# A change to a kernel

A Trainium2 kernel in Tile. Each change is traced through the code before it is run; then its result is given, and at the end why.

## The inputs

From the reference program:

~~~python
D_MODEL = 1024
BATCH = 1
SEQ = 512
DEPTH = 1
MEM_LEN = 256
D_MIX = D_MODEL
HEAD_DIM = 64
SG_WIDTH = D_MIX // 2
SG_GROUPS = SG_WIDTH // HEAD_DIM
SG_CHUNK = 128
NSA_WIDTH = D_MIX - SG_WIDTH
NSA_HEADS = NSA_WIDTH // HEAD_DIM
NSA_KV_HEADS = 2
NSA_GROUP = NSA_HEADS // NSA_KV_HEADS
KV_WIDTH = NSA_KV_HEADS * HEAD_DIM
N_BRANCH = 3
CMP_BLOCK = 32
CMP_STRIDE = 16
CMP_HIDDEN = 256
SLC_BLOCK = 64
SLC_TOPK = 16
WINDOW = 512
Q_BLOCK = 128
FORCE_SCORE = 1e4
IN_COLS = 2 * SG_WIDTH + NSA_WIDTH + 6 * KV_WIDTH + NSA_HEADS * N_BRANCH
MEM_HEADS = 4
MEM_HEAD_DIM = 128
D_FF = 4 * D_MODEL
EPS = 1e-6
DEPTH_2 = 2
GRID_W = 64
CTX_LEN = 256
D_FF_2 = ((8 * D_MODEL // 3 + 255) // 256) * 256
HALF_STEP = 0.5
N_MOD = 9
RMS_EPS = 1e-6
NEG_INF = -1e30
CONV_CH = D_MODEL // 4
CONV_K = 3
POOL_CH = D_MODEL // 4
POOL_WINDOWS = (2, 4, 8, 16)
POOL_GROUP = POOL_CH // 4
NA_HEAD_DIM = 64
NA_CH = D_MODEL // 2
NA_HEADS = NA_CH // NA_HEAD_DIM
NA_KH_MAX = 8
NA_KW = 16
NA_QC = 16
def setup_inputs(seed=0):
    out = dict(first_inputs(seed))
    for name, value in second_inputs(seed + 1).items():
        if name != "x":
            out[name + "_2"] = value
    return out
def setup_inputs(seed=0):
    import zlib
    import numpy as np
    out = dict(_drawn_inputs(seed))
    spreads = {}
    factors = {'sg_ln_g': 3.793,
     'sg_ln_b': 8.0,
     'q_norm_g': 5.044,
     'k_norm_g': 4.7,
     'cmp_b1': 4.897,
     'cmp_b2': 2.968,
     'norm_mem_g': 8.0,
     'mem_kv_norm_g': 8.0,
     'mem_q_norm_g': 8.0,
     'mem_k_norm_g': 8.0,
     'ctx_2': 4.169,
     'b_mod_2': 6.71,
     'norm_g_2': 8.0,
     'pool_scale_2': 26.133,
     'rpb_2': 64.0,
     'final_g_2': 8.18}
    for name, (base, spread) in spreads.items():
        noise = np.random.default_rng([zlib.crc32(name.encode()), seed]).standard_normal(out[name].shape)
        drawn = base * np.exp(spread * noise) if base else spread * noise
        out[name] = __import__('jax').numpy.asarray(drawn.astype(out[name].dtype))
    for name, factor in factors.items():
        out[name] = (out[name] * factor).astype(out[name].dtype)
    return out
~~~

## The kernel

This version passes the check below. Parts that the changes do not touch are left out, as marked.

~~~python
from contextlib import ExitStack
import numpy as np
import concourse.bass as bass
import concourse.tile as tile
from concourse import mybir
F32 = mybir.dt.float32
F32R = mybir.dt.float32r
BF16 = mybir.dt.bfloat16
I32 = mybir.dt.int32
AF = mybir.ActivationFunctionType
OP = mybir.AluOpType
AX = mybir.AxisListType.X
T = 512
TC = 256
EPS = 1e-6
NEG = -1e30
GROUPS2 = [4, 4, 4, 4, 3, 3]
GROUPS1 = [4] * 8
# ... lines 19 to 25 stand in the diff
        self.arrays = {}
        self.parts = {}
        self.size = {}
        self.pieces = {}
    def add(self, flat, keyed):
        for key, a in keyed:
            p, nk, nc = a.shape
            pos = self.size.get(flat, 0)
            self.pieces[key] = (flat, pos, nk, nc)
            self.parts.setdefault(flat, []).append(np.ascontiguousarray(a).reshape(-1))
            self.size[flat] = pos + a.size
    def done(self):
        for flat, parts in self.parts.items():
            self.arrays[flat] = np.concatenate(parts)
        self.parts = {}
def fm(w, key):
    nk = w.shape[0] // 128
# ... lines 43 to 45 left out
    nk = w.shape[0] // 128
# ... lines 47 to 61 left out
def constants():
    p = np.arange(128)
    ident = np.eye(128, dtype=np.float32)
    tri = np.where(p[None, :] > p[:, None], np.float32(NEG), np.float32(0))
    t = np.arange(T)
    n = np.arange(31)
    cmp = np.where(n[None, :] * 16 + 31 <= t[:, None], np.float32(0), np.float32(NEG))
    cmp = cmp.reshape(4, 128, 31).transpose(1, 0, 2).reshape(128, 124)
    diag = np.kron(np.eye(2, dtype=np.float32), np.full((64, 64), 1 / 64, np.float32))
    half = np.kron(np.eye(2, dtype=np.float32), np.ones((64, 1), np.float32))
    ones = np.ones((128, 1), np.float32)
    inv = np.stack([np.repeat([1 / WINDOWS[2 * i], 1 / WINDOWS[2 * i + 1]], 64) for i in range(2)], 1)
    edge = np.ones((128, 2, 16), np.float32)
    for i in range(2):
        for h in range(2):
            w = WINDOWS[2 * i + h]
            left, right = w // 2, w - 1 - w // 2
# ... lines 79 to 85 stand in the diff
        at[k] = (off, a.shape[1])
        off += a.shape[1]
    return at, np.concatenate([a.astype(np.float32) for a in parts.values()], axis=1)
# ... lines 89 to 106 left out
    at, off = {}, 0
    for k, v in vec.items():
        at[k] = (off, v.shape[1])
        off += v.shape[1]
    a["vecs"] = np.concatenate(list(vec.values()), axis=1)
    rows = np.concatenate([i["sg_ln_g"][0], i["sg_ln_b"][0], i["cmp_b2"][0, 1]])
# ... lines 113 to 123 left out
    wm = i["w_mod_2"].reshape(2, 4, 2, 128, 36, 256).transpose(0, 4, 1, 3, 2, 5)
# ... lines 125 to 128 left out
    tiles = np.full((2, 3, 128, 8, 256), np.float32(NEG), np.float32)
# ... lines 130 to 133 left out
        kc, kr = key // 8, key % 8
# ... lines 135 to 142 left out
    a["bias"] = tiles
# ... lines 144 to 176 left out
class Body:
    def __init__(self, ctx, tc, d, out, pk, at, order):
        self.ctx, self.tc, self.nc, self.d, self.out, self.pk, self.at = ctx, tc, tc.nc, d, out, pk, at
        enter = ctx.enter_context
        self.const = enter(tc.tile_pool(name="const", bufs=1))
        self.base = enter(tc.tile_pool(name="base", bufs=1))
        self.wp = enter(tc.tile_pool(name="wp", bufs=3))
        self.tp = enter(tc.tile_pool(name="tp", bufs=5))
        self.sp = enter(tc.tile_pool(name="sp", bufs=14))
        self.pp = enter(tc.tile_pool(name="pp", bufs=5, space=bass.MemoryType.PSUM))
        self.order = order
        self.used = []
        self.dmas = 0
        self.raws = {}
        self.split = []
# ... lines 192 to 198 stand in the diff
            try:
                self.owed -= next(self.queue[0])
            except StopIteration:
                self.queue.pop(0)
        self.owed = min(self.owed, 0.0)
    def finish(self, gen):
        while gen in self.queue:
            try:
                next(self.queue[0])
            except StopIteration:
                self.queue.pop(0)
    def after(self, n, fn):
        self.late.append([n, fn])
# ... lines 212 to 217 left out
    def flush(self):
        while self.late:
            self.late.pop(0)[1]()
    def mm(self):
        return self.pp.tile([128, 512], F32, tag="mm", name="mm")
# ... lines 223 to 231 stand in the diff
        return self.sp.tile([128, 16], F32, tag="kp", name="kp", bufs=8)[:, :n]
    def v(self, key, j=0, n=None):
        off, w = self.at[key]
        return self.vecs[:, off + j:off + j + (w - j if n is None else n)]
    def load_const(self):
# ... lines 237 to 265 stand in the diff
            n = len(self.split)
            _, _, nk, nc = self.pk.pieces[order[n]]
            raw = self.raws.pop(n)
            hi = self.wp.tile([128, 1120], F32R, tag="whi", name="whi")[:, :nk * nc]
            lo = self.wp.tile([128, 1120], F32R, tag="wlo", name="wlo")[:, :nk * nc]
            self.nc.scalar.copy(hi, raw)
            self.nc.vector.tensor_tensor(lo, raw, hi.bitcast(F32), op=OP.subtract)
            self.split.append((hi.rearrange("p (k n) -> p k n", k=nk), lo.rearrange("p (k n) -> p k n", k=nk)))
    def get(self, key):
        i = len(self.used)
        self.used.append(key)
        if self.order is None:
            _, _, nk, nc = self.pk.pieces[key]
            w = [self.wp.tile([128, 1120], F32R, tag=t, name=t)[:, :nk * nc] for t in ("whi", "wlo")]
# ... lines 280 to 287 left out
        self.split[i] = None
# ... lines 289 to 291 left out
        nk = wh.shape[1]
# ... lines 293 to 302 left out
        nk = wh.shape[1]
# ... lines 304 to 310 left out
    def split_to(self, hi, lo, src, pool=False):
        self.nc.scalar.copy(hi, src)
        (self.nc.gpsimd if pool else self.nc.vector).tensor_tensor(lo, src, hi.bitcast(F32), op=OP.subtract)
# ... lines 314 to 317 left out
        for _ in range(3):
# ... lines 319 to 336 left out
        nb = n // 128
        p = self.aux()
        for b in range(nb):
            self.nc.tensor.matmul(p[:, b:b + 1], ss[:, b * 128:(b + 1) * 128], self.c("ones"), start=True, stop=True)
        return self.rstd(p[:, :nb], nb, 1.0 / dim)
    def spread(self, y, nb, p=None, j0=0, step=1):
# ... lines 343 to 369 left out
        for _ in it:
            self.fill(b / 4)
    def new_h(self, c=False):
        n, s = (TC, "c") if c else (T, "")
        return (self.base.tile([128, 8, n], F32R, tag="hh" + s, name="hh"),
                self.base.tile([128, 8, n], F32R, tag="hl" + s, name="hl"))
    def wmod_setup(self):
        nc = self.nc
        self.mod = self.const.tile([128, 2, 2, 72], F32, name="mod")
        self.sc = self.const.tile([128, 2, 8], F32, name="silu_c")
# ... lines 380 to 402 stand in the diff
            for s in range(ns):
                c = self.sc[:, s, 2 * q + k:2 * q + k + 1]
                if q == 0 and k == 0:
                    nc.vector.tensor_scalar(acc[s], w[:, k], c, None, op0=OP.mult)
                else:
# ... lines 408 to 414 stand in the diff
            for h in range(2):
                nc.tensor.matmul(p[:, 2 * s + h:2 * s + h + 1], acc[s][:, h * 128:(h + 1) * 128], self.c("ones"),
                                 start=True, stop=True)
        for s in range(ns):
            nc.vector.tensor_tensor(self.mod[:, l, s, 2 * j:2 * j + 2], p[:, 2 * s:2 * s + 2],
                                    self.v("bmod", l * 72 + 2 * j, 2), op=OP.add)
# ... lines 421 to 449 left out
    def block1(self):
        nc, d, base, tc = self.nc, self.d, self.base, self.tc
        x = base.tile([128, 8, T], F32, tag="x", name="x")
        ss = self.new_ss(T)
        for k in range(8):
# ... lines 455 to 461 stand in the diff
            self.sq_add(ss, x[:, k], k == 0)
        self.wmod_setup()
        hh, hl = self.new_h()
        self.norm_now(0, 0, x, T, ss, self.v("mix_g"), None, hh, hl)
        with tc.tile_pool(name="b1", bufs=1) as self.b1:
            with tc.tile_pool(name="mix1", bufs=1) as mp:
                k_t = mp.tile([128, 2, T], F32, name="k_t")
                v2 = mp.tile([128, 4, 256], F32, name="v2")
                q_t = mp.tile([128, 4, T], F32, name="q_t")
                gates = mp.tile([128, 4, 24], F32, name="gates")
                kc = mp.tile([128, 32], F32, name="kc")
                vc = mp.tile([32, 2, 64], F32, name="vc")
                w2 = mp.tile([128, 2, 2, 64], F32, name="cw2")
                pos = mp.tile([128, 2, 16], F32, name="cpos")
                rows = mp.tile([128, 1088], F32, name="rows")
# ... lines 477 to 552 left out
        hh, hl = self.new_h()
        self.norm_now(FILL_A, FILL_B, x, T, ss, self.v("ffn_g"), None, hh, hl)
        self.ffn1(hh, hl)
    def project_k(self, hh, hl, k_t, gg):
        nc = self.nc
        st = self.aux()
# ... lines 559 to 565 stand in the diff
                nc.tensor.matmul(st[:, (i * 4 + b) * 2:(i * 4 + b) * 2 + 2], sq[:, b * 128:(b + 1) * 128], self.c("half"),
                                 start=True, stop=True)
        y = self.rstd(st[:, :16], 16, 1.0 / 64)
        for i in range(2):
            p = self.mm()
            for b in range(4):
                for h in range(2):
                    j = (i * 4 + b) * 2 + h
                    nc.tensor.matmul(p[64 * h:64 * h + 64, b * 128:(b + 1) * 128], y[:, j:j + 1].to_broadcast([128, 64]),
                                     self.ident, start=True, stop=True)
            nc.vector.scalar_tensor_tensor(k_t[:, i], k_t[:, i], gg[:, 1 + i:2 + i], p, op0=OP.mult, op1=OP.mult)
    def project_q(self, hh, hl, q_t, st_q):
        nc = self.nc
        st = self.aux()
# ... lines 580 to 586 stand in the diff
                j = b * 8 + 2 * g
                nc.tensor.matmul(st[:, j:j + 2], sq[:, b * 128:(b + 1) * 128], self.c("half"), start=True, stop=True)
        nc.vector.tensor_copy(st_q, self.rstd(st[:, :32], 32, 1.0 / 64))
    def project_vg(self, hh, hl, v2, gates):
        nc = self.nc
        ps = [self.mm() for _ in range(4)]
        for half in range(2):
# ... lines 594 to 601 left out
    def compress(self, ksp, w2, kc, vc, rows, gg):
        nc = self.nc
        for i in range(2):
            ps = [self.aux(), self.aux()]
            for q in range(4):
                w1 = self.fc(F32)
                nc.sync.dma_start(w1, self.d["cw1"][i, q])
                for mt in range(2):
                    for j in range(4):
                        nc.tensor.matmul(ps[mt][:, :63], w1[:, j, mt * 128:(mt + 1) * 128], ksp[i][:, 4 * q + j],
# ... lines 612 to 621 stand in the diff
                for h in range(2):
                    for mt in range(2):
                        nc.tensor.matmul(o[64 * h:64 * h + 64, :31], w2[:, i, mt], ht[mt][:, 31 * h:31 * h + 31],
                                         start=mt == 0, stop=mt == 1)
                t = self.small(31)
                nc.vector.tensor_scalar(t, o[:, :31], self.v("cb2"), None, op0=OP.add)
                sq = self.small(31)
# ... lines 629 to 635 stand in the diff
                for h in range(2):
                    for mt in range(2):
                        nc.tensor.matmul(o[:31, 64 * h:64 * h + 64], ht[mt][:, 31 * h:31 * h + 31], w2[:, i, mt],
                                         start=mt == 0, stop=mt == 1)
                    nc.vector.tensor_tensor(vc[:31, h], o[:31, 64 * h:64 * h + 64], rows[:31, 1024:1088], op=OP.add)
    def layer_norm(self, vv, rows):
# ... lines 642 to 652 left out
    def spatial(self, u, vv, sgw, mh, ml):
# ... lines 654 to 662 left out
        for b in range(4):
            sq = self.t2()
# ... lines 665 to 668 left out
        for b in range(4):
            self.to_fm(u[:, b], y[:, b:b + 1], 0, b, self.v("out_g", 0, 4), mh, ml)
            yield 1500
        self.x = self.base.tile([128, 8, T], F32, tag="x", name="x")
# ... lines 673 to 682 stand in the diff
            nc.tensor.transpose(p[:, k * 128:(k + 1) * 128], t[:, k * 128:(k + 1) * 128], self.ident)
        bs = slice(b * 128, (b + 1) * 128)
        if g is None:
            s = p.rearrange("p (k n) -> p k n", k=4)
            nc.scalar.copy(mh[:, k0:k0 + 4, bs], s)
            nc.vector.tensor_tensor(ml[:, k0:k0 + 4, bs], s, mh[:, k0:k0 + 4, bs].bitcast(F32), op=OP.subtract)
            return
        for k in range(4):
            s = p[:, k * 128:(k + 1) * 128]
            nc.scalar.activation(mh[:, k0 + k, bs], s, AF.Copy, scale=g[:, k:k + 1])
            nc.vector.scalar_tensor_tensor(ml[:, k0 + k, bs], s, g[:, k:k + 1], mh[:, k0 + k, bs].bitcast(F32),
                                           op0=OP.mult, op1=OP.subtract)
    def nsa(self, q_t, k_t, v2, gates, kc, vc, st_q, mh, ml):
# ... lines 696 to 699 left out
        P, PT, st = {}, {}, {}
        cur = {}
        def cmp_a(un):
            b, h = un[:2]
            hs = slice(64 * h, 64 * h + 64)
            bs = slice(b * 128, (b + 1) * 128)
            p = self.mm()
# ... lines 707 to 714 stand in the diff
            nc.vector.tensor_scalar(m, m, -1e25, None, op0=OP.max)
            nc.vector.tensor_tensor(s, s, m.unsqueeze(2).to_broadcast([128, 4, 31]), op=OP.subtract)
            r = st_q[:, b * 8 + h:b * 8 + 8:2]
            nc.vector.tensor_tensor(s, s, r.unsqueeze(2).to_broadcast([128, 4, 31]), op=OP.mult)
            nc.scalar.activation(s, s, AF.Exp)
            sm = self.keep(4)
# ... lines 721 to 736 left out
                cur["O"] = self.base.tile([128, T], F32, tag="o", name="o", bufs=2)
# ... lines 738 to 742 left out
            nc.vector.tensor_tensor(cur["O"][:, 256 * h:256 * h + 256].rearrange("p (g n) -> p g n", g=4),
                                    o[:, :256].rearrange("p (g n) -> p g n", g=4),
                                    w.unsqueeze(2).to_broadcast([128, 4, 64]), op=OP.mult)
# ... lines 746 to 762 left out
        def bb(un):
# ... lines 764 to 767 left out
            t = self.mm()[:, :n]
# ... lines 769 to 775 stand in the diff
            if br == 2:
# ... lines 777 to 785 left out
            if br == 1 and g == 3:
# ... lines 787 to 789 left out
                for i in range(2):
# ... lines 791 to 793 left out
                    nc.vector.tensor_tensor(t, po[:, 256 * i:256 * i + 256].rearrange("p (g n) -> p g n", g=4),
                                            wi.unsqueeze(2).to_broadcast([128, 4, 64]), op=OP.mult)
                    nc.vector.tensor_tensor(oh, oh, t, op=OP.add)
                if h == 1:
                    O = cur["O"]
                    ss = self.small(1)
                    sq = self.t2()
# ... lines 801 to 807 stand in the diff
        self.mk = self.b1.tile([128, 4, TC], F32, name="mk")
        self.mv = self.b1.tile([128, 2, T], F32, name="mv")
        ss = self.new_ss(TC)
        for k in range(8):
            self.sq_add(ss, mem[:, k], k == 0)
        hh, hl = self.new_h(True)
        yield 1500
        for _ in self.norm(mem, TC, ss, self.v("kv_g"), None, hh, hl):
# ... lines 816 to 828 left out
                nc.tensor.matmul(a[:, b:b + 1], sq[:, b * 128:(b + 1) * 128], self.c("ones"), start=True, stop=True)
# ... lines 830 to 844 left out
    def mem_attention(self, hh, hl, mh, ml):
        nc = self.nc
        with self.tc.tile_pool(name="matt", bufs=1) as mp:
            q = mp.tile([128, 4, T], F32, name="mq")
            st = self.aux()
# ... lines 850 to 856 stand in the diff
                for b in range(4):
                    nc.tensor.matmul(st[:, 4 * h + b:4 * h + b + 1], sq[:, b * 128:(b + 1) * 128], self.c("ones"),
# ... lines 859 to 861 left out
            self.fill(2500)
            P, PT, po = {}, {}, {}
            def a(un):
# ... lines 865 to 871 left out
                pr = self.t2(TC)
# ... lines 873 to 875 left out
                nc.vector.tensor_scalar(pr, pr, s[:, 1:2], None, op0=OP.mult)
                P[un] = pr
            def bb(un):
                h, b = un
                if b == 0:
                    PT[h] = mp.tile([128, 2, T], F32, tag="mpt", name="mpt", bufs=2)
# ... lines 882 to 888 stand in the diff
                if b < 3:
                    return
                o = self.aux()
                for k in range(2):
                    nc.tensor.matmul(o, self.mv[:, k, h * 128:(h + 1) * 128], PT[h][:, k], start=k == 0, stop=k == 1)
                nc.scalar.copy(mh[:, h], o)
# ... lines 895 to 897 left out
    def ffn1(self, hh, hl):
        nc, x = self.nc, self.x
        with self.tc.tile_pool(name="ffn1", bufs=2) as fp:
# ... lines 901 to 929 left out
    def ctx_chain(self):
# ... lines 931 to 933 left out
        self.ssc = self.new_ss(TC)
# ... lines 935 to 937 left out
        yield from self.norm_c(0, 0)
        yield from self.ffn2(0, 0, False, True)
# ... lines 940 to 953 stand in the diff
    def ffn2(self, l, f, with_x, with_c):
# ... lines 955 to 963 left out
        def tile4(s):
            if s:
                return self.fc(F32R)
            return self.fp.tile([128, 4, T], F32R, tag="g", name="g", bufs=4)
# ... lines 968 to 983 left out
        both = list(range(len(streams)))
# ... lines 985 to 1015 left out
    def norm_x(self, l, i):
        gs, sh = self.mods(l, 0, i)
        self.h = self.new_h()
        self.norm_now(FILL_A, FILL_B, self.x, T, self.ss, gs, sh, *self.h)
    def norm_c(self, l, i):
        gs, sh = self.mods(l, 1, i)
        g = self.keep(8)
        self.nc.vector.tensor_copy(g, gs)
        self.hc = self.new_h(True)
        for _ in self.norm(self.xc, TC, self.ssc, g, sh, *self.hc):
            yield 1500
# ... lines 1027 to 1044 left out
    def kv_c(self, l, k_t, v_t):
        nc = self.nc
        hh, hl = self.hc
        for m in range(4):
            p = self.mm()[:, :TC]
            self.gemm_fm([(p, hh, hl)], self.get((("k", l), m)))
            nc.scalar.copy(k_t[:, m], p)
            yield 2600
        for c in range(2):
            ps = [self.mm() for _ in range(2)]
            for half in range(2):
                self.gemm_tm([(ps[b][:, :256], hh[:, :, b * 128:(b + 1) * 128], hl[:, :, b * 128:(b + 1) * 128])
                              for b in range(2)], self.get((("v", l), c, half)), 4 * half, 8)
                yield 2600
            for b in range(2):
                nc.scalar.copy(v_t.rearrange("p k n -> p (k n)")[:, b * T + 256 * c:b * T + 256 * c + 256], ps[b][:, :256])
    def mixers(self, l, n, h, q_t, y_t, perm):
        nc = self.nc
# ... lines 1063 to 1068 stand in the diff
            return p
        for m in range(4):
# ... lines 1071 to 1117 stand in the diff
            nc.vector.scalar_tensor_tensor(a[:, :n - 1], g[:, 1:], cw[2], a[:, :n - 1], op0=OP.mult, op1=OP.add)
# ... lines 1119 to 1125 stand in the diff
        vcf = vc.rearrange("p k n -> p (k n)").rearrange("p (b n) -> p b n", b=2)
        def a(un):
            j, hd = un
            t, hs = hd // 2, slice(64 * (hd % 2), 64 * (hd % 2) + 64)
# ... lines 1130 to 1136 stand in the diff
                    nc.sync.dma_start(bias[0], self.d["bias"][l, (0, 1, 1, 2)[j], :, hd:hd + 2])
                if j in (0, 3):
                    nc.tensor.matmul(p[:, :256], q, k_t[hs, t, BAND[j]:BAND[j] + 256], start=True, stop=True)
# ... lines 1140 to 1151 left out
            else:
# ... lines 1153 to 1156 left out
                P[un] = pr, s
        def bb(un):
            j, hd = un
            pr, s = P[un]
            nk = 4 if k_t is not None else 2
# ... lines 1162 to 1169 stand in the diff
            if nk == 4:
                nc.vector.tensor_tensor(r, s[:, 2:3], s[:, 3:4], op=OP.add)
# ... lines 1172 to 1175 left out
        def cc(un):
            j, hd = un
            if hd == 0:
                cur["po"] = self.aux()
                cur["O"] = self.base.tile([128, T], F32, tag="o" if k_t is not None else "oc", name="o", bufs=2 if k_t is not None else 1)
# ... lines 1181 to 1187 left out
            for k, v in enumerate(vs):
                nc.tensor.matmul(o, PT[un][:, k * 128:(k + 1) * 128], v, start=k == 0, stop=k == len(vs) - 1)
            cur[hd] = P.pop(un)
            del PT[un]
            if hd == 7:
                O = cur["O"]
# ... lines 1194 to 1200 stand in the diff
        nc = self.nc
        self.need_mods(l, 5)
        gate = self.gate(l, s, 1)
        for m in range(8):
            p = self.mm()[:, :n]
# ... lines 1206 to 1209 left out
    def mix2(self, l):
        nc, tc = self.nc, self.tc
        with tc.tile_pool(name=f"mixa{l}", bufs=1) as ma:
            k_t = ma.tile([128, 4, T], F32, name="k2")
# ... lines 1214 to 1237 stand in the diff
    def block2(self):
# ... lines 1239 to 1256 stand in the diff
            t = self.t2()
            nc.vector.scalar_tensor_tensor(t, self.x[:, k], g[:, k:k + 1], p, op0=OP.mult, op1=OP.mult)
            nc.sync.dma_start(self.out[:, k], t)
def emit(tc, ctx, d, out, pk, at, order, upto=2):
# ... lines 1261 to 1268 left out
def program(pk, at, upto=2):
    import concourse.bacc as bacc
    order = None
    for _ in range(2):
# ... lines 1273 to 1280 left out
        order = body.used
# ... lines 1282 to 1284 left out
    pk, at = lay_out({k: np.asarray(v) for k, v in inputs.items()})
# ... lines 1286 to 1289 left out
~~~

## The check

Each version is built for the chip and then run in the instruction-level simulator with its race detector on. The run must end, and the outputs must be finite and agree with the reference within bounds. A version can fail by a data race, a semaphore race, a deadlock, NaN or inf, wrong values, a read of memory that it has not written, or a refusal by the build. The simulator fills memory that was never written with NaN and refuses most reads of bytes that still belong to an earlier tile. Tile gives a tile its slot at its first write; tiles of one tag take their slots in the order in which the code first writes them, while other ready work may be reordered; a deadlock over slots is found when the kernel is built.

## Change 1, to the kernel above

~~~diff
--- before.py
+++ after.py
@@ -19,7 +19,7 @@
 WINDOWS = (2, 4, 8, 16)
 BAND = (0, 64, 192, 256)
 NA_SCALE = 0.125
-FILL_NSA, FILL_MEM, FILL_NA = 1000, 1500, 600
+FILL_NSA, FILL_MEM, FILL_MIX, FILL_NA = 1000, 1500, 1000, 600
 FILL_A, FILL_B = 2500, 8000
 class Pack:
     def __init__(self):
@@ -79,7 +79,7 @@
             for e in range(8):
                 edge[64 * h:64 * h + 64, i, e] = w / (min(e, left) + right + 1)
                 edge[64 * h:64 * h + 64, i, 8 + e] = w / (left + 1 + min(7 - e, right))
-    parts = dict(ident=ident, tri=tri, cmp=cmp, diag=diag, half=half, ones=ones, inv=inv,
+    parts = dict(tri=tri, diag=diag, ident=ident, cmp=cmp, half=half, ones=ones, inv=inv,
                  edge=edge.reshape(128, 32))
     at, off = {}, 0
     for k, a in parts.items():
@@ -192,7 +192,7 @@
         self.queue = []
         self.owed = 0.0
         self.late = []
-        self.ticks, self.mods_done = -1, 0
+        self.parts, self.mods_done, self.wm = 0, 0, []
     def fill(self, ns):
         self.owed += ns
         while self.owed > 0 and self.queue:
@@ -223,9 +223,11 @@
     def aux(self):
         return self.pp.tile([128, 512], F32, tag="aux", name="aux", bufs=3)
     def t2(self, n=512):
-        return self.tp.tile([128, 544], F32, tag="t2", name="t2")[:, :n]
-    def small(self, n=64):
-        return self.sp.tile([128, 64], F32, tag="sm", name="sm")[:, :n]
+        return self.tp.tile([128, 528], F32, tag="t2", name="t2")[:, :n]
+    def tc_(self, n=TC):
+        return self.tp.tile([128, 272], F32, tag="tc", name="tc")[:, :n]
+    def small(self, n=32):
+        return self.sp.tile([128, 32], F32, tag="sm", name="sm")[:, :n]
     def fc(self, dt):
         return self.base.tile([128, 4, TC], dt, tag="fc", name="fc", bufs=4)
     def keep(self, n):
@@ -237,29 +239,30 @@
         nc, d = self.nc, self.d
         self.cat = constants()[0]
         n = sum(w for _, w in self.cat.values())
-        cst = self.const.tile([128, n], F32, name="cst")
-        nc.sync.dma_start(cst, d["cst"])
+        cst = self.const.tile([128, n - 256], F32, name="cst")
+        nc.sync.dma_start(cst, d["cst"][:, 256:])
+        tri = self.t2(128)
+        nc.sync.dma_start(tri, d["cst"][:, :128])
         self.cst = cst
         def c(key):
             off, w = self.cat[key]
-            return cst[:, off:off + w]
+            return cst[:, off - 256:off - 256 + w]
         self.c = c
         self.vecs = self.const.tile([128, d["vecs"].shape[1]], F32, name="vecs")
         nc.sync.dma_start(self.vecs, d["vecs"])
-        self.kv_ready = False
+        self.kv_ready = [False, False]
         self.ident = c("ident")
         self.tri16 = self.const.tile([128, 128], BF16, name="tri16")
         self.id16 = self.const.tile([128, 128], BF16, name="id16")
-        nc.vector.tensor_copy(self.tri16, c("tri"))
+        nc.vector.tensor_copy(self.tri16, tri)
         nc.vector.tensor_copy(self.id16, self.ident)
-        self.poolw = self.const.tile([128, 2, 2, 128], F32, name="poolw")
-        nc.sync.dma_start(self.poolw, d["poolw"])
+        self.poolw = {}
     def ensure(self, i):
         order = self.order
         while len(self.split) <= min(i, len(order) - 1):
-            while self.dmas < len(order) and self.dmas < len(self.split) + 4:
+            while self.dmas < len(order) and self.dmas < len(self.split) + 3:
                 flat, pos, nk, nc = self.pk.pieces[order[self.dmas]]
-                raw = self.wp.tile([128, 1120], F32, tag="raw", name="raw", bufs=4)[:, :nk * nc]
+                raw = self.wp.tile([128, 1120], F32, tag="raw", name="raw", bufs=3)[:, :nk * nc]
                 self.nc.sync.dma_start(raw, self.d[flat][pos:pos + 128 * nk * nc].rearrange("(p n) -> p n", p=128))
                 self.raws[self.dmas] = raw
                 self.dmas += 1
@@ -380,23 +383,22 @@
         nc.scalar.activation(self.sc[:, 0], self.v("c"), AF.Silu)
         nc.scalar.activation(self.sc[:, 1], self.v("cc"), AF.Silu)
     def tick(self):
-        self.ticks += 1
-        i, q = divmod(self.ticks, 4)
-        if i > 72 or (i == 72 and q):
-            return
-        if q == 0 and i:
-            self.wmod_end()
-            self.mods_done = i
-        if i < 72:
-            self.wmod_part(i, q)
+        for _ in range(2 if self.parts < 40 else 1):
+            i, q = divmod(self.parts, 4)
+            self.parts += 1
+            if q == 2 and 0 < i <= 72:
+                self.wmod_end()
+                self.mods_done = i
+            if i < 72:
+                self.wmod_part(i, q)
     def wmod_part(self, i, q):
         nc = self.nc
         l, j = divmod(i, 36)
         ns = 1 if l == 1 and j >= 20 else 2
         if q == 0:
             acc = [self.wp.tile([128, 256], F32, tag=f"acc{s}", name="acc", bufs=2) for s in range(ns)]
-            self.wm = l, j, acc
-        acc = self.wm[2]
+            self.wm.append((l, j, acc))
+        acc = self.wm[-1][2]
         w = self.wp.tile([128, 2, 256], F32, tag="wm", name="wm", bufs=2)
         nc.sync.dma_start(w, self.d["wmod"][l, j, q])
         for k in range(2):
@@ -408,7 +410,7 @@
                     nc.vector.scalar_tensor_tensor(acc[s], w[:, k], c, acc[s], op0=OP.mult, op1=OP.add)
     def wmod_end(self):
         nc = self.nc
-        l, j, acc = self.wm
+        l, j, acc = self.wm.pop(0)
         ns = len(acc)
         p = self.aux()
         for s in range(ns):
@@ -455,7 +457,7 @@
             nc.sync.dma_start(x[:, k], d["xT"][:, k])
         self.load_const()
         if self.order:
-            self.ensure(-1)
+            self.ensure(0)
         mem = base.tile([128, 8, TC], F32, tag="xc", name="mem")
         nc.sync.dma_start(mem, d["memT"])
         for k in range(8):
@@ -559,7 +561,7 @@
         for i in range(2):
             p = self.mm()
             self.gemm_fm([(p, hh, hl)], self.get(("in", 2 + i)))
-            nc.vector.tensor_copy(k_t[:, i], p)
+            nc.scalar.copy(k_t[:, i], p)
             sq = self.t2()
             nc.scalar.activation(sq, p, AF.Square)
             for b in range(4):
@@ -580,7 +582,7 @@
         for g in range(4):
             p = self.mm()
             self.gemm_fm([(p, hh, hl)], self.get(("in", 4 + g)))
-            nc.vector.tensor_copy(q_t[:, g], p)
+            nc.scalar.copy(q_t[:, g], p)
             sq = self.t2()
             nc.scalar.activation(sq, p, AF.Square)
             for b in range(4):
@@ -612,10 +614,13 @@
                                          start=q == 0 and j == 0, stop=q == 3 and j == 3)
                 yield 1700
             bias = self.small(2)
-            ht = self.small(64), self.small(64)
+            ht = self.tc_(64), self.tc_(64)
             for mt in range(2):
                 nc.vector.tensor_tensor(bias[:, mt:mt + 1], ps[mt][:, 62:63], self.v("cb1", 2 * i + mt, 1), op=OP.add)
                 nc.scalar.activation(ht[mt][:, :62], ps[mt][:, :62], AF.Gelu_apprx_tanh, bias=bias[:, mt:mt + 1])
+            if i == 0:
+                diag = self.tc_(128)
+                nc.sync.dma_start(diag, self.d["cst"][:, 128:256])
             yield 1500
             o = self.aux()
             if i == 0:
@@ -629,7 +634,7 @@
                 nc.vector.tensor_tensor(sq, t, t, op=OP.mult)
                 p2 = self.aux()
                 yield 1000
-                nc.tensor.matmul(p2[:, :31], self.c("diag"), sq, start=True, stop=True)
+                nc.tensor.matmul(p2[:, :31], diag, sq, start=True, stop=True)
                 y = self.rstd(p2[:, :31], 31, 1.0)
                 nc.vector.scalar_tensor_tensor(kc[:, :31], t, gg[:, 0:1], y, op0=OP.mult, op1=OP.mult)
             else:
@@ -673,10 +678,10 @@
         nc.sync.dma_start(self.x, self.d["xT"])
     def to_fm(self, a, r, k0, b, g, mh, ml):
         nc = self.nc
-        t = self.t2()
         if r is None:
             t = a
         else:
+            t = self.t2()
             nc.vector.tensor_scalar(t, a, r, None, op0=OP.mult)
         p = self.mm()
         for k in range(4):
@@ -707,8 +712,7 @@
             for g in range(4):
                 nc.tensor.matmul(p[:, 31 * g:31 * g + 31], q_t[hs, g, bs], kc[hs, :31], start=True, stop=True)
             s = mp.tile([128, 4, 31], F32, tag="cs", name="cs", bufs=2)
-            off, _ = self.cat["cmp"]
-            msk = self.cst[:, off + 31 * b:off + 31 * b + 31].unsqueeze(1).to_broadcast([128, 4, 31])
+            msk = self.c("cmp")[:, 31 * b:31 * b + 31].unsqueeze(1).to_broadcast([128, 4, 31])
             nc.vector.tensor_tensor(s, p[:, :124].rearrange("p (g n) -> p g n", g=4), msk, op=OP.add)
             m = self.small(4)
             nc.vector.reduce_max(m, s, axis=AX)
@@ -769,7 +773,7 @@
             for k in range(b + 1):
                 nc.tensor.transpose(t[:, k * 128:(k + 1) * 128], P[un][:, k * 128:(k + 1) * 128], self.ident)
             PT[un] = self.t2(n)
-            nc.vector.tensor_copy(PT[un], t)
+            nc.scalar.copy(PT[un], t)
             del P[un]
         def cc(un):
             b, h, br, g = un
@@ -801,7 +805,7 @@
                     nc.scalar.activation(sq, O, AF.Square, accum_out=ss)
                     y = self.keep(1)
                     nc.vector.tensor_copy(y, self.rstd(ss, 1, 1.0 / 512))
-                    self.after(3, lambda: self.to_fm(O, y, 4, b, self.v("out_g", 4, 4), mh, ml))
+                    self.after(5, lambda: self.to_fm(O, y, 4, b, self.v("out_g", 4, 4), mh, ml))
         yield from self.pipeline(units, a, bb, cc)
     def mem_kv(self, mem):
         nc = self.nc
@@ -850,7 +854,7 @@
             for h in range(4):
                 p = self.mm()
                 self.gemm_fm([(p, hh, hl)], self.get(("mq", h)))
-                nc.vector.tensor_copy(q[:, h], p)
+                nc.scalar.copy(q[:, h], p)
                 sq = self.t2()
                 nc.scalar.activation(sq, p, AF.Square)
                 self.fill(600)
@@ -882,7 +886,7 @@
                 t = self.mm()
                 for k in range(2):
                     nc.tensor.transpose(t[:, k * 128:(k + 1) * 128], P[un][:, k * 128:(k + 1) * 128], self.ident)
-                nc.vector.tensor_copy(PT[h][:, :, b * 128:(b + 1) * 128], t[:, :256].rearrange("p (k n) -> p k n", k=2))
+                nc.scalar.copy(PT[h][:, :, b * 128:(b + 1) * 128], t[:, :256].rearrange("p (k n) -> p k n", k=2))
                 del P[un]
             def cc(un):
                 h, b = un
@@ -940,14 +944,14 @@
         yield from self.norm_c(0, 1)
         self.kc, self.vc = self.fc(F32), self.fc(F32)
         yield from self.kv_c(0, self.kc, self.vc)
-        self.kv_ready = True
+        self.kv_ready[0] = True
         q_t, y_t = self.fc(F32), self.fc(F32)
         yield from self.mixers(0, TC, self.hc, q_t, y_t, False)
         mh, ml = self.new_h(True)
         for k in range(4):
             self.split_to(mh[:, k], ml[:, k], y_t[:, k])
         yield 1000
-        yield from self.attend(q_t, None, None, self.kc, self.vc, 0, 2, mh, ml, None)
+        yield from self.attend(q_t, None, None, self.kc, self.vc, 0, 2, lambda: (mh, ml), None, self.tc_)
         self.ssc = self.new_ss(TC)
         yield from self.mix_out(0, 1, TC, self.xc, self.ssc, mh, ml)
         yield from self.norm_c(0, 2)
@@ -1063,6 +1067,7 @@
         hh, hl = h
         rows = (lambda ap: ap.rearrange("p (c r) -> p r c", r=8)) if perm else (lambda ap: ap)
         flat = (lambda ap: ap.rearrange("p (r c) -> p r c", c=64)) if perm else (lambda ap: ap)
+        t2 = self.t2 if perm else self.tc_
         def piece(m):
             p = self.mm()[:, :n]
             self.gemm_fm([(p, hh, hl)], self.get((("x", l), m)))
@@ -1071,47 +1076,56 @@
             p = piece(m)
             nc.scalar.activation(q_t[:, m], p, AF.Copy, scale=NA_SCALE)
             yield n * 10
+        todo = []
+        if l not in self.poolw:
+            self.poolw[l] = self.const.tile([128, 2, 128], F32, tag="poolw", name="poolw", bufs=1)
+            nc.sync.dma_start(self.poolw[l], self.d["poolw"][:, l])
         inv, edge = self.c("inv"), self.c("edge").rearrange("p (i e) -> p i e", i=2)
         for i in range(2):
             p = piece(4 + i)
-            v = self.t2(n + 32)
-            s = self.t2(n + 32)
-            w = self.t2(n + 32)
+            v = t2(n + 16)
+            s = t2(n + 16)
+            w = t2(n + 16)
             for t in (v, s, w):
-                nc.gpsimd.memset(t[:, :16], 0.0)
-                nc.gpsimd.memset(t[:, n + 16:], 0.0)
-            mid = slice(16, 16 + n)
+                nc.gpsimd.memset(t[:, :8], 0.0)
+                nc.gpsimd.memset(t[:, n + 8:], 0.0)
+            mid = slice(8, 8 + n)
             nc.scalar.copy(flat(v[:, mid]), rows(p))
             yield n * 10
             add = lambda o, a_, b_: nc.vector.tensor_tensor(o, a_, b_, op=OP.add)
             if i == 0:
-                add(s[:, 8:n + 24], v[:, 8:n + 24], v[:, 7:n + 23])
-                add(w[64:, mid], s[64:, 15:15 + n], s[64:, 17:17 + n])
+                add(s[:, 1:n + 16], v[:, 1:n + 16], v[:, :n + 15])
+                add(w[64:, mid], s[64:, 7:7 + n], s[64:, 9:9 + n])
                 nc.vector.tensor_copy(w[:64, mid], s[:64, mid])
             else:
-                add(s[:, 2:n + 32], v[:, 2:n + 32], v[:, 1:n + 31])
-                add(w[:, 3:n + 30], s[:, 2:n + 29], s[:, 4:n + 31])
-                add(s[:, 5:n + 28], w[:, 3:n + 26], w[:, 7:n + 30])
-                add(w[64:, mid], s[64:, 12:12 + n], s[64:, 20:20 + n])
+                add(s[:, 1:n + 16], v[:, 1:n + 16], v[:, :n + 15])
+                add(w[:, 2:n + 15], s[:, 1:n + 14], s[:, 3:n + 16])
+                add(s[:, 4:n + 13], w[:, 2:n + 11], w[:, 6:n + 15])
+                add(w[64:, mid], s[64:, 4:4 + n], s[64:, 12:12 + n])
                 nc.vector.tensor_copy(w[:64, mid], s[:64, mid])
-            e0, e1 = w[:, 16:24], w[:, n + 8:n + 16]
+            e0, e1 = w[:, 8:16], w[:, n:n + 8]
             nc.vector.tensor_tensor(e0, e0, edge[:, i, :8], op=OP.mult)
             nc.vector.tensor_tensor(e1, e1, edge[:, i, 8:], op=OP.mult)
             nc.vector.scalar_tensor_tensor(w[:, mid], w[:, mid], inv[:, i:i + 1], v[:, mid], op0=OP.mult, op1=OP.subtract)
-            yield 3000
-            p2 = self.mm()[:, :n]
-            nc.tensor.matmul(p2, self.poolw[:, l, i], w[:, mid], start=True, stop=True)
-            nc.scalar.activation(rows(y_t[:, 2 + i]), flat(p2), AF.Copy, scale=self.v("pscale", 2 * l + i, 1))
+            def project(i=i, w=w):
+                p2 = self.mm()[:, :n]
+                nc.tensor.matmul(p2, self.poolw[l][:, i], w[:, mid], start=True, stop=True)
+                nc.scalar.activation(rows(y_t[:, 2 + i]), flat(p2), AF.Copy, scale=self.v("pscale", 2 * l + i, 1))
+            todo.append(project)
+            if i:
+                todo.pop(0)()
         for i in range(2):
             pc = piece(6 + 3 * i)
-            c = self.t2(n)
+            c = t2(n)
             nc.scalar.copy(c, pc)
             yield n * 10
             ph = piece(7 + 3 * i)
-            g = self.t2(n)
+            if todo:
+                todo.pop(0)()
+            g = t2(n)
             nc.vector.tensor_tensor(flat(g), rows(ph), rows(c), op=OP.mult)
             yield n * 10
-            a = self.t2(n)
+            a = t2(n)
             cw = [self.v("conv", l * 6 + 2 * k + i, 1) for k in range(3)]
             nc.vector.tensor_scalar(a, g, cw[1], None, op0=OP.mult)
             nc.vector.scalar_tensor_tensor(a[:, 1:], g[:, :n - 1], cw[0], a[:, 1:], op0=OP.mult, op1=OP.add)
@@ -1119,7 +1133,7 @@
             pb = piece(8 + 3 * i)
             nc.vector.tensor_tensor(rows(y_t[:, i]), rows(pb), flat(a), op=OP.mult)
             yield n * 10
-    def attend(self, q_t, k_t, v_t, kc, vc, l, nb, mh, ml, pool):
+    def attend(self, q_t, k_t, v_t, kc, vc, l, nb, mixed, pool, tmp):
         nc = self.nc
         units = [(j, hd) for j in range(nb) for hd in range(8)]
         P, PT, cur, bias = {}, {}, {}, {}
@@ -1130,7 +1144,7 @@
             q = q_t[hs, t, j * 128:(j + 1) * 128]
             p = self.mm()
             s = self.keep(4)
-            pr = self.t2()
+            pr = tmp()
             if k_t is not None:
                 if hd % 2 == 0:
                     bias[0] = pool.tile([128, 2, 256], F32, tag="bias", name="bias", bufs=2)
@@ -1162,8 +1176,8 @@
             t = self.mm()
             for k in range(nk):
                 nc.tensor.transpose(t[:, k * 128:(k + 1) * 128], pr[:, k * 128:(k + 1) * 128], self.ident)
-            PT[un] = self.t2()
-            nc.vector.tensor_copy(PT[un][:, :nk * 128], t[:, :nk * 128])
+            PT[un] = self.t2() if nk == 4 else tmp()
+            nc.scalar.copy(PT[un][:, :nk * 128], t[:, :nk * 128])
             if hd == 0:
                 cur["r", j] = self.keep(8)
             r = cur["r", j][:, hd:hd + 1]
@@ -1194,7 +1208,7 @@
                 for h in range(8):
                     nc.vector.tensor_scalar(O[:, 64 * h:64 * h + 64], cur["po"][:, 64 * h:64 * h + 64], cur[h], None,
                                             op0=OP.mult)
-                self.after(2, lambda: self.to_fm(O, None, 4, j, None, mh, ml))
+                self.after(2, lambda: self.to_fm(O, None, 4, j, None, *mixed()))
         yield from self.pipeline(units, a, bb, cc)
         self.flush()
     def mix_out(self, l, s, n, x, ss, mh, ml):
@@ -1214,24 +1228,39 @@
             v_t = ma.tile([128, 6, T], F32, name="v2")
             q_t = ma.tile([128, 4, T], F32, name="q2")
             self.kv_x(l, k_t, v_t)
-            if l:
-                self.run(self.norm_c(l, 1))
-                self.kc, self.vc = self.fc(F32), self.fc(F32)
-                self.run(self.kv_c(l, self.kc, self.vc))
-            with tc.tile_pool(name=f"mixb{l}", bufs=1) as mb:
-                y_t = mb.tile([128, 4, T], F32, name="y2")
-                self.run(self.mixers(l, T, self.h, q_t, y_t, True))
-                mh, ml = self.new_h()
-                for k in range(4):
-                    self.split_to(mh[:, k], ml[:, k], y_t[:, k], True)
-            while not self.kv_ready:
-                self.fill(1000)
             with tc.tile_pool(name=f"bias{l}", bufs=2) as pool:
-                for c in self.attend(q_t, k_t, v_t, self.kc, self.vc, l, 4, mh, ml, pool):
-                    self.fill(FILL_NA)
+                with tc.tile_pool(name=f"mixb{l}", bufs=1) as mb:
+                    y_t = mb.tile([128, 4, T], F32, name="y2")
+                    work = self.mixers(l, T, self.h, q_t, y_t, True)
+                    for n, _ in enumerate(work):
+                        self.fill(FILL_MIX)
+                        if n == 8:
+                            break
+                    while not self.kv_ready[l]:
+                        self.fill(1000)
+                    out = []
+                    ring = []
+                    tmp = lambda: ring[0].tile([128, T], F32, tag="p", name="p") if ring else self.t2()
+                    att = self.attend(q_t, k_t, v_t, self.kc, self.vc, l, 4, lambda: out, pool, tmp)
+                    for n, _ in enumerate(work):
+                        if n < 2:
+                            next(att)
+                    out += self.new_h()
+                    mh, ml = out
+                    for k in range(4):
+                        self.split_to(mh[:, k], ml[:, k], y_t[:, k])
+                with tc.tile_pool(name=f"att{l}", bufs=4) as ap:
+                    ring.append(ap)
+                    for c in att:
+                        self.fill(FILL_NA)
         self.ss = self.new_ss(T)
         self.run(self.mix_out(l, 0, T, self.x, self.ss, mh, ml))
         self.norm_x(l, 2)
+    def ctx_last(self):
+        yield from self.norm_c(1, 1)
+        self.kc, self.vc = self.fc(F32), self.fc(F32)
+        yield from self.kv_c(1, self.kc, self.vc)
+        self.kv_ready[1] = True
     def run(self, gen):
         for _ in gen:
             pass
@@ -1239,18 +1268,25 @@
         nc, tc = self.nc, self.tc
         self.norm_x(0, 0)
         for l in range(2):
-            with tc.tile_pool(name=f"ffn{l}0", bufs=2) as self.fp:
-                for c in self.ffn2(l, 0, True, l == 1):
-                    if c == "x":
-                        self.norm_x(l, 1)
-            self.mix2(l)
-            self.finish(self.chain)
-            with tc.tile_pool(name=f"ffn{l}1", bufs=2) as self.fp:
-                for c in self.ffn2(l, 1, True, l == 0):
-                    if c == "x" and l == 0:
-                        self.norm_x(1, 0)
-            if l == 0:
-                self.run(self.norm_c(1, 0))
+            for f in range(2):
+                both = (l, f) in ((0, 1), (1, 0))
+                with tc.tile_pool(name=f"ffn{l}{f}", bufs=2) as self.fp:
+                    work = self.ffn2(l, f, True, both)
+                    for c in work:
+                        if c == "x":
+                            break
+                    if both:
+                        self.queue.insert(0, work)
+                    if (l, f) != (1, 1):
+                        self.norm_x(l + f, 1 - f)
+                    self.finish(work)
+                    if (l, f) == (0, 1):
+                        self.run(self.norm_c(1, 0))
+                    if (l, f) == (1, 0):
+                        self.queue.append(self.ctx_last())
+                if f == 0:
+                    self.mix2(l)
+                    self.finish(self.chain)
         p = self.spread(self.col_rstd(self.ss, T, 1024), 4)
         g = self.v("fin_g")
         for k in range(8):
~~~

### Trace

1. Inventory, in the diff's order.
 - `FILL_MIX` is added.
 - The `constants` order becomes tri, diag, ident, cmp, half, ones, inv, edge.
 - `parts` and the list `wm` replace `ticks`.
 - `t2` goes to 528 columns, `tc_` is a new tag of 272, and `small` goes to 32.
 - `cst` loses 256 columns, and `tri` is loaded into a `t2` tile.
 - `poolw` is loaded per layer, and `raw` goes from 4 to 3 bufs.
 - `tick` is rewritten, and `ensure(0)` replaces `ensure(-1)`.
 - Several PSUM evacuations move from Vector to Scalar.
 - `compress` uses `tc_` for `ht` and `diag`.
 - `to_fm` takes its `t2` lazily, and `after(3)` becomes `after(5)`.
 - `kv_ready` becomes a list, and `attend` gets `mixed` and `tmp`.
 - `mixers` has 8 columns of padding and deferred `project` calls.
 - `mix2`, `ctx_last` and `block2` are re-interleaved.

2. Constants. The offsets are tri 0, diag 128, ident 256. `d["cst"][:, 256:]` fills a tile of n-256 columns, and `c(key)` subtracts 256, so ident sits at 0 and cmp at 128. Could an old read land at a negative offset? The printed reads of tri and diag are replaced: `tri` comes by DMA from `[:, :128]` before the copy to `tri16`, and `diag` from `[:, 128:256]` before its matmul. The mask now uses `self.c("cmp")[:, 31*b:...]`, the same columns. Any other user in the left-out lines is unseen.

3. Widths. Printed `small` requests are 1, 2, 4 and 31, and `rstd(st[:, :32], 32, ...)` needs at most 32. The two 64-wide ones, `ht`, moved to `tc_`, where 62 columns are written and slices 31h to 31h+31 are read. `mixers` asks for n+16: 528 on `t2` and 272 on `tc_`, exact fits. Context `attend` uses 256 columns of `tc_`, and `PT[un][:, :256]` fits its default width.

4. Pool windows for i=1, n=512, width 528.
 - `s[:, 1:528]` reads v 1..527 and 0..526.
 - `w[:, 2:527]` reads s 1..525 and 3..527.
 - `s[:, 4:525]` reads w 2..522 and 6..526.
 - The 16 window reads s 4..515 and 12..523, all inside 4..524.

 Is any border column unwritten? v is zeroed at 0..7 and 520..527 and copied in 8..519. The last output at column 519 reaches v[526], which is zero. The shifts match left w//2, right w-1-w//2. The edges `w[:, 8:16]` and `w[:, 512:520]` are the first and last eight outputs. For i=0 the reads 7..518 and 9..520 lie inside s 1..527. Each lane pair starts on one partition, 0 or 64, so no Vector instruction has inputs in different quadrants, the case the Trainium skill's VectorE page warns of.

5. Deferred projection. Does the closure take the wrong w? `project(i=i, w=w)` binds both. At i=0 it is queued. At i=1 the second is queued and `todo.pop(0)()` runs the first. The second runs after `ph` in conv 0. Slots: w0, v1, s1, w1 are four of five across the i=1 yield. w1 takes a slot freed by v0 or s0, whose last readers precede it. One slot remains for chain work run by `fill`. A left-out body holding two `t2` at once would press on it, but w0's release needs only its own matmul, whose inputs are complete. This is a residual risk, not a cycle visible in print. Context mixers use `tc`, off this ring.

6. `poolw[l]` has one slot. Layer 0's readers are the x and the context mixers. `self.finish(self.chain)` follows `mix2(0)`, so all are traced before layer 1's tile, which waits for their release. `d["poolw"][:, l]` is [128,2,128], matching the tile.

7. `tick`. Part 0 (i=0, q=0) appends acc 0. Part 4 appends acc 1. Part 6 (i=1, q=2) pops acc 0 and sets `mods_done` to 1. Part 8 needs a third acc, and acc 0 is then released: two bufs suffice. In the middle, l=1 j=20 has ns=1, and `ns = len(acc)` follows the popped entry. Last: part 290 (i=72, q=2) pops acc 71 and sets `mods_done` to 72, and `wmod_part` is skipped. `wmod_part` uses `self.wm[-1]`, which is the open group. The ring closes.

8. Weights. `ensure(0)` issues pieces 0, 1, 2 into three raw slots and splits piece 0. With len(split)=1 the limit is 4, so piece 3 takes the slot of raw 0, already read by both split instructions. No cycle.

9. `mix2`, first part. Yields of `mixers`: four for q, one each for the two pools, three for conv 0. n==8 is the ninth, so conv 0 is done. `work` is still referenced, so the break leaves it suspended. `kv_ready[0]` is set by the chain, and `kv_ready[1]` by `ctx_last`, appended before `mix2(1)`. The wait ends, and `self.kc` and `self.vc` are read only afterwards.

10. `mix2`, second part. Conv 1 yields three times, and `next(att)` runs after c and after g. Are `t2` slots enough? c is read last by g's product. With pr0, pr1, g and a, plus a possible PT0, the live count is five at most, once c is free. No `fill` runs in this loop. `bias[0]` comes from a pool open since before `mixb`.

11. Could `*mixed()` see an empty list? `to_fm` is queued at hd==7, far beyond two steps, and `out += self.new_h()` comes first. The new `hh` is written after conv 1's last read of `self.h`. The `att` pool (4 × 2048 bytes) opens after `mixb` (8192 bytes) closes. Its tiles wait for `y_t`'s readers in `split_to`.

12. Space. `tc` adds 5440 bytes per partition. `t2` gives back 320, `small` 1792, raw 4480, cst 1024 and poolw 1024, net minus 3200. `bias` (4096 in its printed tag) now overlaps `mixb`, so that phase grows about 900. The total cannot be formed from print.

13. `block2`. The `norm_x` arguments `(l+f, 1-f)` give (0,1), (1,0), (1,1), as before. For `both`, `work` goes to `queue[0]` and `fill` advances it, so its yields after "x" must be numbers. `ctx_chain` already runs `ffn2` with context only through the queue, which supports that; the body is left out. `finish(work)` drains it inside the `fp` pool. The x-only runs stop at "x", where `ss` was already complete for a norm. `norm_x` writes `self.h`, which the remaining context part does not use.

14. Evacuations. `scalar.copy` from PSUM to fp32 SBUF is legal, since ScalarE reads PSUM at element alignment per the Trainium skill's PSUM page. Tile orders the Square after it. `after(5)` keeps one `kp` slot and one of two `o` tiles a little longer; a new O comes only with the next block b.

15. Weighing. No certain fault is printed. The riskiest access is w0 held across the i=1 pool yield, with one free `t2` slot, closed by `todo.pop(0)()` needing only finished inputs. Left-out `ffn2` and `pipeline` code keeps a deadlock as the main alternative. The forecast is a pass.

Verdict before the run: it passes the check (chance of passing: 73 in 100).

### Result

The version passed the check.

## Why change 1 passed

A near version deadlocked:

~~~text
DeadlockException: Deadlock detected!
Tile bias_15259 (needed by I-15260, InstDMACopy from kernel.py::1142) is waiting for a slot of tag 'bias' (without tag= or offset=, a tile's tag is its name) of pool 'bias0' (bufs=2); all of that tag's slots are held by bias_15098, bias_15148.
Tile t2_15087 (needed by I-15088, InstTensorCopy from kernel.py::1171) is waiting for a slot of tag 't2' (without tag= or offset=, a tile's tag is its name) of pool 'tp' (bufs=5); all of that tag's slots are held by t2_14903, t2_15060, t2_15061, t2_15062, t2_15072.
[cut]
~~~

From that version to this one (the hunks that bear on the fault; 8 others are left out):

~~~diff
--- before.py
+++ after.py
@@ -224,11 +224,13 @@
         return self.pp.tile([128, 512], F32, tag="aux", name="aux", bufs=3)
     def t2(self, n=512):
-        return self.tp.tile([128, 544], F32, tag="t2", name="t2")[:, :n]
-    def small(self, n=64):
-        return self.sp.tile([128, 64], F32, tag="sm", name="sm")[:, :n]
+        return self.tp.tile([128, 528], F32, tag="t2", name="t2")[:, :n]
+    def tc_(self, n=TC):
+        return self.tp.tile([128, 272], F32, tag="tc", name="tc")[:, :n]
+    def small(self, n=32):
+        return self.sp.tile([128, 32], F32, tag="sm", name="sm")[:, :n]
     def fc(self, dt):
         return self.base.tile([128, 4, TC], dt, tag="fc", name="fc", bufs=4)
     def keep(self, n):
-        return self.sp.tile([128, 16], F32, tag="kp", name="kp", bufs=16)[:, :n]
+        return self.sp.tile([128, 16], F32, tag="kp", name="kp", bufs=8)[:, :n]
     def v(self, key, j=0, n=None):
         off, w = self.at[key]
@@ -947,5 +952,5 @@
             self.split_to(mh[:, k], ml[:, k], y_t[:, k])
         yield 1000
-        yield from self.attend(q_t, None, None, self.kc, self.vc, 0, 2, lambda: (mh, ml), None)
+        yield from self.attend(q_t, None, None, self.kc, self.vc, 0, 2, lambda: (mh, ml), None, self.tc_)
         self.ssc = self.new_ss(TC)
         yield from self.mix_out(0, 1, TC, self.xc, self.ssc, mh, ml)
@@ -1063,4 +1068,5 @@
         rows = (lambda ap: ap.rearrange("p (c r) -> p r c", r=8)) if perm else (lambda ap: ap)
         flat = (lambda ap: ap.rearrange("p (r c) -> p r c", c=64)) if perm else (lambda ap: ap)
+        t2 = self.t2 if perm else self.tc_
         def piece(m):
             p = self.mm()[:, :n]
@@ -1072,28 +1078,31 @@
             yield n * 10
         todo = []
+        if l not in self.poolw:
+            self.poolw[l] = self.const.tile([128, 2, 128], F32, tag="poolw", name="poolw", bufs=1)
+            nc.sync.dma_start(self.poolw[l], self.d["poolw"][:, l])
         inv, edge = self.c("inv"), self.c("edge").rearrange("p (i e) -> p i e", i=2)
         for i in range(2):
             p = piece(4 + i)
-            v = self.t2(n + 32)
-            s = self.t2(n + 32)
-            w = self.t2(n + 32)
+            v = t2(n + 16)
+            s = t2(n + 16)
+            w = t2(n + 16)
             for t in (v, s, w):
-                nc.gpsimd.memset(t[:, :16], 0.0)
-                nc.gpsimd.memset(t[:, n + 16:], 0.0)
-            mid = slice(16, 16 + n)
+                nc.gpsimd.memset(t[:, :8], 0.0)
+                nc.gpsimd.memset(t[:, n + 8:], 0.0)
+            mid = slice(8, 8 + n)
             nc.scalar.copy(flat(v[:, mid]), rows(p))
             yield n * 10
             add = lambda o, a_, b_: nc.vector.tensor_tensor(o, a_, b_, op=OP.add)
             if i == 0:
-                add(s[:, 8:n + 24], v[:, 8:n + 24], v[:, 7:n + 23])
-                add(w[64:, mid], s[64:, 15:15 + n], s[64:, 17:17 + n])
+                add(s[:, 1:n + 16], v[:, 1:n + 16], v[:, :n + 15])
+                add(w[64:, mid], s[64:, 7:7 + n], s[64:, 9:9 + n])
                 nc.vector.tensor_copy(w[:64, mid], s[:64, mid])
             else:
-                add(s[:, 2:n + 32], v[:, 2:n + 32], v[:, 1:n + 31])
-                add(w[:, 3:n + 30], s[:, 2:n + 29], s[:, 4:n + 31])
-                add(s[:, 5:n + 28], w[:, 3:n + 26], w[:, 7:n + 30])
-                add(w[64:, mid], s[64:, 12:12 + n], s[64:, 20:20 + n])
+                add(s[:, 1:n + 16], v[:, 1:n + 16], v[:, :n + 15])
+                add(w[:, 2:n + 15], s[:, 1:n + 14], s[:, 3:n + 16])
+                add(s[:, 4:n + 13], w[:, 2:n + 11], w[:, 6:n + 15])
+                add(w[64:, mid], s[64:, 4:4 + n], s[64:, 12:12 + n])
                 nc.vector.tensor_copy(w[:64, mid], s[:64, mid])
-            e0, e1 = w[:, 16:24], w[:, n + 8:n + 16]
+            e0, e1 = w[:, 8:16], w[:, n:n + 8]
             nc.vector.tensor_tensor(e0, e0, edge[:, i, :8], op=OP.mult)
             nc.vector.tensor_tensor(e1, e1, edge[:, i, 8:], op=OP.mult)
@@ -1108,5 +1117,5 @@
         for i in range(2):
             pc = piece(6 + 3 * i)
-            c = self.t2(n)
+            c = t2(n)
             nc.scalar.copy(c, pc)
             yield n * 10
@@ -1114,8 +1123,8 @@
             if todo:
                 todo.pop(0)()
-            g = self.t2(n)
+            g = t2(n)
             nc.vector.tensor_tensor(flat(g), rows(ph), rows(c), op=OP.mult)
             yield n * 10
-            a = self.t2(n)
+            a = t2(n)
             cw = [self.v("conv", l * 6 + 2 * k + i, 1) for k in range(3)]
             nc.vector.tensor_scalar(a, g, cw[1], None, op0=OP.mult)
@@ -1125,5 +1134,5 @@
             nc.vector.tensor_tensor(rows(y_t[:, i]), rows(pb), flat(a), op=OP.mult)
             yield n * 10
-    def attend(self, q_t, k_t, v_t, kc, vc, l, nb, mixed, pool):
+    def attend(self, q_t, k_t, v_t, kc, vc, l, nb, mixed, pool, tmp):
         nc = self.nc
         units = [(j, hd) for j in range(nb) for hd in range(8)]
@@ -1136,5 +1145,5 @@
             p = self.mm()
             s = self.keep(4)
-            pr = self.t2()
+            pr = tmp()
             if k_t is not None:
                 if hd % 2 == 0:
@@ -1168,5 +1177,5 @@
             for k in range(nk):
                 nc.tensor.transpose(t[:, k * 128:(k + 1) * 128], pr[:, k * 128:(k + 1) * 128], self.ident)
-            PT[un] = self.t2()
+            PT[un] = self.t2() if nk == 4 else tmp()
             nc.scalar.copy(PT[un][:, :nk * 128], t[:, :nk * 128])
             if hd == 0:
@@ -1231,5 +1240,7 @@
                         self.fill(1000)
                     out = []
-                    att = self.attend(q_t, k_t, v_t, self.kc, self.vc, l, 4, lambda: out, pool)
+                    ring = []
+                    tmp = lambda: ring[0].tile([128, T], F32, tag="p", name="p") if ring else self.t2()
+                    att = self.attend(q_t, k_t, v_t, self.kc, self.vc, l, 4, lambda: out, pool, tmp)
                     for n, _ in enumerate(work):
                         if n < 2:
@@ -1239,6 +1250,8 @@
                     for k in range(4):
                         self.split_to(mh[:, k], ml[:, k], y_t[:, k])
-                for c in att:
-                    self.fill(FILL_NA)
+                with tc.tile_pool(name=f"att{l}", bufs=4) as ap:
+                    ring.append(ap)
+                    for c in att:
+                        self.fill(FILL_NA)
         self.ss = self.new_ss(T)
         self.run(self.mix_out(l, 0, T, self.x, self.ss, mh, ml))
~~~

It holds because the tiles that layer 0's two attentions and the context mixer keep across a yield no longer share one five-slot tag. The context mixer takes its buffers through `t2 = self.t2 if perm else self.tc_`. The context attention gets `self.tc_`. After `ring.append(ap)` the x attention's `pr` comes from tag `p` with four slots. During `mix2`, `t2` is left with the x mixer, the x-side `PT[un]`, the `pr` tiles taken before that append, and short temporaries.

In the near version `v`, `s`, `w`, `pr` and `PT[un]` of both streams all came from `self.t2()`. Its message has t2_15087, needed by the copy at kernel.py::1171 (the `PT[un]` copy), waiting while five other `t2` tiles hold every slot. Three have consecutive numbers, t2_15060 to t2_15062, likely one `v`, `s`, `w` triple of the context mixer that `fill` advances between attention steps. The wait for a `bias` slot in `bias0` likely follows, because the attention could not free its bias tiles.

The rule is the stated one: tiles of one tag are first written in code order, so a tile waiting at the head of a full tag also blocks the tag's later tiles. The message is cut, so which holder could not release is likely, not shown. The build found the cycle, so no program reached a chip.

The trace in hindsight. The forecast was right. Step 5 touched the deciding line, "Context mixers use `tc`, off this ring", but as an aside. Step 15 then named w0 and `todo.pop(0)()` as the main risk, and the near version contains that line yet deadlocked. The separation by tag is the printed difference that bears on the `t2` message, so the reasons close the real risk only in part. Steps 5 and 15 let w0's release rest on finished inputs alone, which is incomplete: its matmul first writes `p2 = self.mm()[:, :n]`, so it also needs an `mm` slot. Steps 5 and 10 counted slots without the left-out `pipeline`. Step 3 on `rstd` and step 13 on `ffn2` also rested on left-out bodies. The pass settles the slot doubts of steps 5 and 10 and the space doubt of step 12 for this build.

To carry over. When two interleaved generators draw tiles from one tag, add up the slots both hold across every yield, and check which requests a change moves to a separate tag or pool.
